# A change to a kernel

A Trainium2 kernel in raw Bass. Each change is traced through the code before it is run; then its result is given, and at the end why.

## The inputs

From the reference program:

~~~python
D_MODEL = 1024
BATCH = 1
SEQ = 256
DEPTH = 1
DEC_BATCH = 8
DEC_SEQ = 16
PAST_LEN = 128
CHUNK = 64
MIX_WIDTH = D_MODEL
HEAD_DIM = 64
ATTN_WIDTH = MIX_WIDTH // 2
ATTN_HEADS = ATTN_WIDTH // HEAD_DIM
CONV_DIM = MIX_WIDTH - ATTN_WIDTH
CONV_GROUPS = CONV_DIM // HEAD_DIM
CONV_K = 3
PROJ_COLS = 3 * ATTN_WIDTH + ATTN_HEADS + 3 * CONV_DIM
Q_BLOCK = 128
N_GROUPS = 4
EXPERTS_PER_GROUP = 8
TOP_K_IN_GROUP = 2
D_EXPERT = 256
RMS_EPS = 1e-6
FORGET_BIAS_INIT = 3.0
kernel_name = "hybrid_fox_shortconv_hiermoe_stream_step"
_drawn_inputs = setup_inputs
def setup_inputs(seed: int = 0) -> dict:
    key = jax.random.key(seed)
    ks = jax.random.split(key, 20)
    nrm = jax.random.normal
    f32 = jnp.float32
    return {
        "x_prompt": nrm(ks[0], (BATCH, SEQ, D_MODEL), f32),
        "x_sample": nrm(ks[1], (DEC_BATCH, DEC_SEQ, D_MODEL), f32),
        "cache_k": nrm(ks[2], (DEPTH, DEC_BATCH, PAST_LEN, ATTN_HEADS, HEAD_DIM), f32),
        "cache_v": nrm(ks[3], (DEPTH, DEC_BATCH, PAST_LEN, ATTN_HEADS, HEAD_DIM), f32),
        "cache_logf": jax.nn.log_sigmoid(FORGET_BIAS_INIT + nrm(ks[4], (DEPTH, DEC_BATCH, PAST_LEN, ATTN_HEADS), f32)),
        "state_conv": nrm(ks[5], (DEPTH, DEC_BATCH, CONV_K - 1, CONV_DIM), f32),
        "norm_mix_g": 1.0 + 0.02 * nrm(ks[6], (DEPTH, D_MODEL), f32),
        "w_in": nrm(ks[7], (DEPTH, D_MODEL, PROJ_COLS), f32) * D_MODEL ** -0.5,
        "b_forget": FORGET_BIAS_INIT + 0.5 * nrm(ks[8], (DEPTH, ATTN_HEADS), f32),
        "conv_w": nrm(ks[9], (DEPTH, CONV_K, CONV_DIM), f32) * CONV_K ** -0.5,
        "norm_attn_g": 1.0 + 0.02 * nrm(ks[10], (DEPTH, ATTN_WIDTH), f32),
        "norm_conv_g": 1.0 + 0.02 * nrm(ks[11], (DEPTH, CONV_DIM), f32),
        "w_out": nrm(ks[12], (DEPTH, MIX_WIDTH, D_MODEL), f32) * MIX_WIDTH ** -0.5,
        "norm_ffn_g": 1.0 + 0.02 * nrm(ks[13], (DEPTH, D_MODEL), f32),
        "w_router_group": nrm(ks[14], (DEPTH, D_MODEL, N_GROUPS), f32) * D_MODEL ** -0.5,
        "b_router_group": 0.01 * nrm(ks[15], (DEPTH, N_GROUPS), f32),
        "w_router_expert": nrm(ks[16], (DEPTH, N_GROUPS, D_MODEL, EXPERTS_PER_GROUP), f32) * D_MODEL ** -0.5,
        "b_router_expert": 0.01 * nrm(ks[17], (DEPTH, N_GROUPS, EXPERTS_PER_GROUP), f32),
        "w_expert_gate_up": nrm(ks[18], (DEPTH, N_GROUPS, EXPERTS_PER_GROUP, D_MODEL, 2 * D_EXPERT), f32) * D_MODEL ** -0.5,
        "w_expert_down": nrm(ks[19], (DEPTH, N_GROUPS, EXPERTS_PER_GROUP, D_EXPERT, D_MODEL), f32) * D_EXPERT ** -0.5,
        "norm_final_g": 1.0 + 0.02 * nrm(jax.random.fold_in(key, 99), (D_MODEL,), f32),
    }
def setup_inputs(seed=0):
    import zlib
    import numpy as np
    out = dict(_drawn_inputs(seed))
    spreads = {}
    factors = {'norm_attn_g': 11.781,
     'norm_conv_g': 11.954,
     'b_router_group': 64.0,
     'b_router_expert': 33.192,
     'norm_final_g': 8.105,
     'norm_ffn_g': 5.068}
    for name, (base, spread) in spreads.items():
        noise = np.random.default_rng([zlib.crc32(name.encode()), seed]).standard_normal(out[name].shape)
        drawn = base * np.exp(spread * noise) if base else spread * noise
        out[name] = __import__('jax').numpy.asarray(drawn.astype(out[name].dtype))
    for name, factor in factors.items():
        out[name] = (out[name] * factor).astype(out[name].dtype)
    return out
~~~

## The kernel

This version passes the check below. Parts that the changes do not touch are left out, as marked.

~~~python
import concourse.bass as bass
from concourse import mybir
from contextlib import ExitStack
P = 128
D = 1024
KT = D // P
SEQ = 256
NB = 8
NQ = 16
PAST = 128
H = 8
HD = 64
A = H * HD
C = D - A
CT = C // P
NTOK = SEQ + NB * NQ
TT = NTOK // P
# ... lines 18 to 23 left out
EPS = 1e-6
NEG = -1.0e30
SLOTS = 32
WIDE = 4
LIST = NTOK
PAIRS = 2 * NTOK
QUADS = E // WIDE
HALF_K = KT // 2
FAR = 1.0e6
# ... lines 33 to 39 stand in the diff
    i32 = mybir.dt.int32
    u32 = mybir.dt.uint32
# ... lines 42 to 48 stand in the diff
    ctx = ExitStack()
    with ctx:
        def sb(name, shape, dt=f32):
            return ctx.enter_context(nc.sbuf_tensor(name, shape, dt))
        def sem(name):
            return ctx.enter_context(nc.semaphore(name))
        gu_ring = sb("gu_ring", [P, RING, KT * 2 * F])
        dn_ring = sb("dn_ring", [P, RING, FT * D])
# ... lines 57 to 61 left out
            "C": dn_ring[:, 0:2, :].rearrange("p r (k n) -> p (r k) n", n=C),
            "h": dn_ring[:, 2:4, :].rearrange("p r (k n) -> p (r k) n", n=C),
        }
        wo = [gu_ring[:, 0, :].rearrange("p (c n) -> p c n", c=CT),
# ... lines 66 to 72 stand in the diff
        key_rows = r_xs[:, D:D + 2 * NTOK].rearrange("p (c t) -> p c t", c=2)
        pickT0 = r_xs[:, D + 2 * NTOK:D + 3 * NTOK]
        pickT = r_xs[:, D + 3 * NTOK:D + 4 * NTOK]
        r_xT = sb("r_xT", [P, KT * NTOK])
        xT = r_xT[:, :].rearrange("p (k t) -> p k t", k=KT)
        x2T = r_xT[:, 0:TT * D].rearrange("p (t k q) -> p t k q", t=TT, k=KT)
        xgT = [r_xT[:, D * i:D * (i + 1)].rearrange("p (k s) -> p k s", k=KT) for i in range(2)]
        yo = [r_xT[:, D * t:D * (t + 1)] for t in range(TT)]
        r_qz = sb("r_qz", [P, H * NTOK])
        qz = r_qz[:, 0:H * SEQ].rearrange("p (h t) -> p h t", h=H)
        qs = r_qz[:, H * SEQ:].rearrange("p (c b s q) -> p c b s q", c=CT, b=NB, s=2)
        xn2 = r_qz[:, 0:TT * D].rearrange("p (t d) -> p t d", t=TT)
        r_kT = sb("r_kT", [P, CT, NTOK])
# ... lines 86 to 88 left out
        BT = sb("BT", [P, CT, NTOK])
        oB = sb("oB", [P, CT, NTOK])
        r_U = sb("r_U", [P, CT * (SEQ + 2 + NB * (NQ + 2))])
        Up = r_U[:, 0:CT * (SEQ + 2)].rearrange("p (c t) -> p c t", c=CT)
        Us = r_U[:, CT * (SEQ + 2):].rearrange("p (c b t) -> p c b t", c=CT, b=NB)
        sqB = r_U[:, 0:CT * NTOK].rearrange("p (c t) -> p c t", c=CT)
        sqA = BT
        oT = sb("oT", [P, CT, NTOK])
        r_kc = sb("r_kc", [P, 2, 512])
        krow = [r_kc[:, i, :] for i in range(2)]
        kc = [r_kc[:, i, :].rearrange("p (c s) -> p c s", c=CT) for i in range(2)]
        r_sc = sb("r_sc", [P, 512])
        scores = [r_sc[:, 256 * i:256 * (i + 1)] for i in range(2)]
# ... lines 102 to 108 stand in the diff
        pick = [BT_flat[:, NTOK * i:NTOK * (i + 1)].rearrange("p (t s) -> p t s", t=TT) for i in range(2)]
        pick0 = BT_flat[:, 2 * NTOK:3 * NTOK].rearrange("p (t s) -> p t s", t=TT)
        ranked = BT_flat[:, 3 * NTOK:3 * NTOK + 2 * TT * SLOTS].rearrange("p (c t s) -> p c t s", c=2, t=TT)
        slot_no = r_U[:, D:D + P]
        tmpc = sb("tmpc", [P, NTOK])
        gbc = r_U[:, 0:D]
        ident = sb("ident", [P, P])
# ... lines 116 to 122 left out
        iota_q = sb("iota_q", [P, NQ])
        iota_e = sb("iota_e", [P, E])
        tok_id = sb("tok_id", [P, TT])
        pid = sb("pid", [P, 1], i32)
        pmod_i = sb("pmod_i", [P, 1], i32)
# ... lines 128 to 141 stand in the diff
        lfc = sb("lfc", [P, NB, H])
        lf = sb("lf", [P, TT, H])
        fa = sb("fa", [P, TT, H])
        fb = sb("fb", [P, TT, H])
        fz = sb("fz", [P, TT, H])
# ... lines 147 to 151 left out
        cq_s = sb("cq_s", [P, NB])
# ... lines 153 to 155 left out
        ss = sb("ss", [P, 6])
        nv = sb("nv", [P, 9])
        nln = sb("nln", [P, 9])
        nr0 = sb("nr0", [P, 9])
        nt = sb("nt", [P, 9])
        rs1 = sb("rs1", [P, TT])
# ... lines 162 to 212 left out
        banks = [ctx.enter_context(nc.psum_tensor(f"bank{i}", [P, 512], f32)) for i in range(8)]
        bT, bG, bS, bO = banks[0:2], banks[2:4], banks[4:6], banks[6:8]
        bC = [bG[1], bS[1]]
# ... lines 216 to 223 stand in the diff
        ld_cv = [sem(f"ld_cv{i}") for i in range(4)]
        consts = sem("consts")
# ... lines 226 to 234 stand in the diff
        g_evac_act = sem("g_evac_act")
        g_evac_dve = sem("g_evac_dve")
        qz_zero = sem("qz_zero")
        f_full = sem("f_full")
        fz_done = sem("fz_done")
        sp_done = sem("sp_done")
# ... lines 241 to 317 left out
        y2_done = sem("y2_done")
        nv3_done = sem("nv3_done")
        nr3_done = sem("nr3_done")
# ... lines 321 to 327 stand in the diff
        first_oB = 3 * CT + 4
        jobs_at[first_oB - 1] = [("ssB",), ("ssA", 0)]
        for i, keys in enumerate((
# ... lines 331 to 339 left out
        for ct in range(CT):
            late.setdefault(at["B", ct] + 1, []).append(("conv", ct))
# ... lines 342 to 373 left out
        g_kinds = [("q", ct) for ct in range(CT)] + [("k", ct) for ct in range(CT)] + [("v", t) for t in range(TT)]
        g_kinds += [key for n in sorted(jobs_at) for key in jobs_at[n] if key[0] != "x2"]
        g_of = {key: j for j, key in enumerate(g_kinds)}
# ... lines 377 to 386 left out
            return (n % H, n // H) if n < 2 * H else (None, n - 2 * H)
        block = ctx.enter_context(nc.Block())
        @block.sync
# ... lines 390 to 408 stand in the diff
            sp.dma_start(wr[:, :, 0:G], a["w_router_group"].rearrange("(p k) g -> p k g", k=KT)).then_inc(ld_rt, 16)
            for gi in range(G):
                sp.dma_start(wr[:, :, G + gi * EG:G + (gi + 1) * EG],
                             a["w_router_expert"][gi].rearrange("(p k) e -> p k e", k=KT)).then_inc(ld_rt, 16)
            sp.dma_start(br[:, 0:G], a["b_router_group"].partition_broadcast(P)).then_inc(ld_rt, 16)
            sp.dma_start(br[:, G:G + E], a["b_router_expert"].partition_broadcast(P)).then_inc(ld_rt, 16)
# ... lines 415 to 417 left out
            def load_up(n, h, half):
                ks = slice(half * HALF_K * 2 * F, (half + 1) * HALF_K * 2 * F)
# ... lines 420 to 429 left out
            sp.dma_start(gbc, a["norm_ffn_g"].partition_broadcast(P)).then_inc(ld_gain, 16)
            for b in range(4, NB):
                sp.wait_ge(t_full, t_kc[b - 4] + 1)
# ... lines 433 to 455 left out
                    e = sp.value_load(ov_regs[0:1, bass.ds(i, 1)], min_val=0, max_val=E - 1)
                    sp.dma_start(gu_ring[:, 0, :], w_gu[e]).then_inc(ov_w, 16)
                    sp.dma_start(dn_ring[:, 0, :].rearrange("p (j n) -> p j n", j=FT), w_dn[e]).then_inc(ov_w, 16)
# ... lines 459 to 464 stand in the diff
            g.affine_select(out=ident[:, :], in_=ident[:, :], compare_op=ALU.not_equal, fill=1.0, base=0,
                            pattern=[[-1, P]], channel_multiplier=1).then_inc(consts, 1)
            g.affine_select(out=t_le[:, :], in_=ones[:, :], compare_op=ALU.is_ge, fill=0.0, base=0,
                            pattern=[[1, P]], channel_multiplier=-1).then_inc(consts, 1)
            g.affine_select(out=t_lt[:, :], in_=ones[:, :], compare_op=ALU.is_ge, fill=0.0, base=-1,
                            pattern=[[1, P]], channel_multiplier=-1).then_inc(consts, 1)
            g.affine_select(out=t_gt[:, :], in_=ones[:, :], compare_op=ALU.is_ge, fill=0.0, base=-1,
                            pattern=[[-1, P]], channel_multiplier=1).then_inc(consts, 1)
            g.memset(causal[:, :], 0.0).then_inc(consts, 1)
            pool.wait_ge(consts, 7)
            g.affine_select(out=t_str[:, :].rearrange("p (b q) -> p b q", b=NB),
                            in_=t_le[:, :].rearrange("p (b q) -> p b q", b=NB), compare_op=ALU.is_ge, fill=0.0,
                            base=0, pattern=[[-NQ, NB], [0, NQ]], channel_multiplier=1).then_inc(consts, 1)
            g.affine_select(out=causal[:, :], in_=causal[:, :], compare_op=ALU.is_ge, fill=NEG, base=0,
                            pattern=[[-1, P]], channel_multiplier=1).then_inc(consts, 1)
            g.affine_select(out=of_stream[:, :], in_=ones[:, 0:NB], compare_op=ALU.is_ge, fill=0.0, base=0,
                            pattern=[[-NQ, NB]], channel_multiplier=1).then_inc(consts, 1)
            pool.wait_ge(consts, 10)
            g.affine_select(out=of_stream[:, :], in_=of_stream[:, :], compare_op=ALU.is_ge, fill=0.0, base=NQ - 1,
                            pattern=[[NQ, NB]], channel_multiplier=-1).then_inc(consts, 1)
            g.iota(iota_q[:, :], [[1, NQ]], base=0, channel_multiplier=0,
                   allow_small_or_imprecise_dtypes=True).then_inc(consts, 1)
            g.iota(iota_e[:, :], [[1, E]], base=0, channel_multiplier=0,
                   allow_small_or_imprecise_dtypes=True).then_inc(consts, 1)
            g.iota(tok_id[:, :], [[P, TT]], base=0, channel_multiplier=1,
                   allow_small_or_imprecise_dtypes=True).then_inc(consts, 1)
            g.iota(pid[:, :], [[0, 1]], base=0, channel_multiplier=1).then_inc(consts, 1)
            g.iota(slot_id[:, :], [[P, QUADS]], base=0, channel_multiplier=1,
                   allow_small_or_imprecise_dtypes=True).then_inc(consts, 1)
            g.memset(nc_p[:, :], 0.0).then_inc(consts, 1)
            g.memset(r_qz[:, :], 0.0).then_inc(qz_zero, 1)
# ... lines 496 to 501 stand in the diff
                pool.dma_start(kdst, krow[t % 2]).then_inc(st_krow[t % 2], 16)
            pool.wait_ge(lf_done, 1)
            pool.dma_start(o["lf_p"].rearrange("(t p) h -> p t h", p=P), lf[:, 0:QT, :]).then_inc(st_out, 16)
# ... lines 505 to 509 left out
            def gains(o_part, sq, gain, k):
# ... lines 511 to 513 left out
                g.tensor_tensor(o_part, o_part, gain.unsqueeze(2).to_broadcast([P, CT, w]), ALU.mult).then_inc(gain_done, 1)
            def gains_a(t):
                pool.wait_ge(o_evac, UNITS if t == TT - 1 else (t + 1) * H)
                ts = slice(t * P, (t + 1) * P)
                gains(oT[:, :, ts], sqA[:, :, ts], gA, t + 2)
            def spread_lf(b):
# ... lines 520 to 529 stand in the diff
            spread_lf(2)
            spread_lf(3)
            gains_a(1)
            for b in range(4, NB):
# ... lines 534 to 537 left out
            pool.wait_ge(t_evac, T_LAST + 1)
            pool.dma_start(o["conv_p"], last_row[0:2, :]).then_inc(st_out, 16)
            pool.dma_start(o["conv_s"], last_row[2:2 + 2 * NB, :]).then_inc(st_out, 16)
# ... lines 541 to 544 left out
        def _(act):
            s = nc.scalar
            chain = [0]
            def link(ins):
# ... lines 549 to 573 stand in the diff
                if kind == "q":
                    if n == 0:
                        act.wait_ge(qz_zero, 1)
                    for half in range(2):
                        rows = slice(half * HD, (half + 1) * HD)
                        s.activation(qz[rows, 2 * n + half, :], bank[rows, 0:SEQ], ACT.Copy, scale=HD ** -0.5)
                        ins = s.activation(qs[rows, n, :, half, :], bank[rows, SEQ:NTOK].rearrange("p (b q) -> p b q", b=NB),
                                           ACT.Copy, scale=HD ** -0.5)
                elif kind == "v":
                    ins = s.activation(V[:, n, :], bank[:, :], ACT.Copy)
                else:
# ... lines 585 to 592 stand in the diff
                    act.wait_ge(st_krow[t % 2], 16)
                s.activation(krow[t % 2], bT[(T_K + t) % 2][:, :], ACT.Copy).then_inc(t_evac, 1)
            for t in range(TT):
                g_copy(2 * CT + t)
            def estimate(key):
                if key[0] == "nr2":
                    act.wait_ge(nv2_done, key[1] + 1)
                    cs = slice(6 + key[1], 7 + key[1])
                else:
                    act.wait_ge(*g_place[g_of[key]])
                    cs = slice(TT, 2 * TT) if key == ("ssB",) else slice(key[1], key[1] + 1)
                link(s.activation(nln[:, cs], nv[:, cs], ACT.Ln))
                s.activation(nr0[:, cs], nln[:, cs], ACT.Exp, scale=-0.5).then_inc(nr_done, 1)
            def square(t):
                act.wait_ge(*g_place[g_of["oA", t, 1]])
                s.activation(x2T[:, t, :, :].rearrange("p k q -> p (k q)"), X[:, t, :], ACT.Square, accum_out=ss[:, TT + t:TT + t + 1]).then_inc(ss2_done, 1)
            def x2_evac(t):
                act.wait_ge(ss2_done, t + 1)
                for half in range(2):
                    j = t_x2[t] + half
                    act.wait_ge(t_full, j + 1)
                    s.activation(x2T[:, t, 4 * half:4 * half + 4, :], bT[j % 2][:, :].rearrange("p (k q) -> p k q", k=4),
                                 ACT.Copy).then_inc(t_evac, 1)
            def scale_rows(t):
                act.wait_ge(rs2_done, t + 1)
                act.wait_ge(t_full, t_x2[t] + 2)
                s.activation(xn2[:, t, :], xn2[:, t, :], ACT.Copy, scale=rs2[:, t:t + 1]).then_inc(xn2_scaled, 1)
            for n in range(UNITS + 3):
# ... lines 621 to 625 left out
                if 2 * H <= n + 1 < UNITS:
                    b = n + 1 - 2 * H
                    j = t_kc[b]
                    act.wait_ge(t_full, j + 1)
# ... lines 630 to 633 left out
                    s.activation(kc[b % 2], bT[j % 2][:, :].rearrange("p (c s) -> p c s", c=CT), ACT.Copy).then_inc(t_evac, 1)
                if n < UNITS:
# ... lines 636 to 640 left out
                    s.activation(probs[n % 2][:, 0:w], scores[n % 2][:, 0:w], ACT.Exp, bias=nmax[:, n % 2:n % 2 + 1],
                                 accum_out=psum_[:, n % 2:n % 2 + 1]).then_inc(exp_done, 1)
# ... lines 643 to 648 left out
                if 0 <= n - 1 < UNITS:
# ... lines 650 to 652 left out
                    act.wait_ge(t_full, t_p[m] + 1)
                    if m >= 2:
                        act.wait_ge(pv_full, m - 1)
                    s.activation(pT[m % 2][:, 0:w], bT[t_p[m] % 2][:, 0:w], ACT.Copy).then_inc(t_evac, 1)
            act.wait_ge(t_full, T_LAST + 1)
            s.activation(last_row, bT[T_LAST % 2][0:2 + 2 * NB, :], ACT.Copy).then_inc(t_evac, 1)
# ... lines 659 to 664 left out
            act.dma_start(gbc, a["norm_final_g"].partition_broadcast(P)).then_inc(ld_gain, 16)
            act.wait_ge(oh_done, TT)
            s.activation(ge[:, :, :], ge[:, :, :], ACT.Exp).then_inc(gexp_done, 1)
            s.activation(wd[:, :], wd[:, :], ACT.Exp).then_inc(gexp_done, 1)
            def rows_evac(n):
                for half in range(2):
# ... lines 671 to 673 left out
                    s.activation(xgT[n % 2][:, 4 * half:4 * half + 4, :], bT[half][:, :].rearrange("p (k q) -> p k q", k=4),
                                 ACT.Copy).then_inc(xgt_evac, 1)
            def gate_exp(n):
# ... lines 677 to 679 left out
                s.activation(glu[n % 2][:, 0:F], bG[0][:, 0:F], ACT.Exp, scale=-1.0).then_inc(gexp, 1)
            def step(n):
# ... lines 682 to 686 left out
                s.activation(hT[:, :, :], bS[0][:, 0:FT * P].rearrange("p (j q) -> p j q", j=FT), ACT.Copy).then_inc(ht_evac, 1)
# ... lines 688 to 692 left out
                s.activation(y_rows[:, 0:512], bO[0][:, :], ACT.Copy, scale=w_all[:, n:n + 1]).then_inc(y_evac_a, 1)
# ... lines 694 to 705 left out
            with act.If(n_ov > 0):
                with act.Fori(0, n_ov) as i:
# ... lines 708 to 713 left out
                    s.activation(glu[0][0:SLOTS, 0:F], bG[0][0:SLOTS, 0:F], ACT.Exp, scale=-1.0).then_inc(ov_ex, 1)
                    act.wait_ge(ov_ht, i + 1)
                    s.activation(hT[:, :, 0:SLOTS], bS[0][:, 0:FT * SLOTS].rearrange("p (j q) -> p j q", j=FT), ACT.Copy).then_inc(ov_he, 1)
# ... lines 717 to 719 left out
                    s.activation(y_rows[0:SLOTS, 0:512], bO[0][0:SLOTS, :], ACT.Copy, scale=w_ov[0:SLOTS, :]).then_inc(y_evac_a, 1)
            act.wait_ge(y2_done, 1)
            for t in range(TT):
                s.activation(yo[t], X[:, t, :], ACT.Square, accum_out=ss[:, t:t + 1]).then_inc(ss3_done, 1)
            act.wait_ge(nv3_done, 1)
            link(s.activation(nln[:, 0:TT], nv[:, 0:TT], ACT.Ln))
            s.activation(nr0[:, 0:TT], nln[:, 0:TT], ACT.Exp, scale=-0.5).then_inc(nr3_done, 1)
# ... lines 727 to 731 left out
        def _(dve):
            v = nc.vector
            chain = [0]
            def link(ins):
                chain[0] += 1
                ins.then_inc(dve_chain, 1)
                dve.wait_ge(dve_chain, chain[0])
            def inv_sqrt(out, n0, n1, done, count, ready=None):
                dve.wait_ge(done, count)
                link(v.tensor_tensor(nt[:, n0:n1], nr0[:, n0:n1], nr0[:, n0:n1], ALU.mult))
                link(v.tensor_tensor(nt[:, n0:n1], nt[:, n0:n1], nv[:, n0:n1], ALU.mult))
                link(v.tensor_scalar(nt[:, n0:n1], nt[:, n0:n1], -0.5, 1.5, ALU.mult, ALU.add))
                ins = v.tensor_tensor(out, nt[:, n0:n1], nr0[:, n0:n1], ALU.mult)
                if ready is None:
# ... lines 746 to 765 stand in the diff
            v.scalar_tensor_tensor(lf[:, :, :], fz[:, :, :], 0.0, fa[:, :, :], ALU.min, ALU.subtract).then_inc(lf_done, 1)
            dve.wait_ge(decay_full, 1)
            link(v.tensor_copy(cum[:, :, :], bS[1][:, 0:TT * H].rearrange("p (t h) -> p t h", t=TT)))
            v.tensor_single_scalar(nc_p[0:H, :], bS[1][0:H, 32:32 + SEQ], -1.0, ALU.mult)
            v.tensor_single_scalar(lfn[:, :, :], lf[:, QT, :].unsqueeze(2).to_broadcast([P, H, NQ]), -1.0, ALU.mult)
            v.tensor_tensor(cmul[:, :, :], same_q[:, :].unsqueeze(1).to_broadcast([P, H, NQ]),
                            cum[:, QT, :].unsqueeze(2).to_broadcast([P, H, NQ]), ALU.mult).then_inc(cmul_done, 1)
            dve.wait_ge(cq_full, 1)
            v.tensor_copy(cq_s[:, :], bS[0][:, 0:NB]).then_inc(decay_done, 1)
            dve.wait_ge(decay_done, 1)
            def softmax_max(n):
                hd, q = unit(n)
                sc, bank = scores[n % 2], bS[n % 2]
# ... lines 779 to 781 left out
                if hd is None:
                    cq = cq_s[:, q:q + 1]
                    v.tensor_scalar(sc[:, 0:PAST], bank[:, 0:PAST], cq, None, ALU.add)
# ... lines 785 to 795 left out
            def softmax_norm(n):
# ... lines 797 to 800 left out
                if n >= 2:
                    dve.wait_ge(t_full, t_p[n - 2] + 1)
# ... lines 803 to 810 left out
            def out_evac_unit(n):
# ... lines 812 to 814 left out
                if hd is None:
                    for half in range(2):
                        rows = slice(half * HD, (half + 1) * HD)
                        src = bank[rows, 0:CT * 2 * NQ].rearrange("p (c s q) -> p c s q", c=CT, s=2)[:, :, half, :]
                        ins = v.tensor_copy(oT[rows, :, SEQ + q * NQ:SEQ + (q + 1) * NQ], src)
                else:
                    rows = slice((hd % 2) * HD, (hd % 2 + 1) * HD)
                    ins = v.tensor_copy(oT[rows, hd // 2, q * P:(q + 1) * P], bank[rows, 0:P])
                ins.then_inc(o_evac, 1)
            def conv_in(j):
                ct = g_kinds[j][1]
                bank = bG[j % 2]
                dve.wait_ge(*g_place[g_of["C", ct]])
                dve.wait_ge(g_full, j + 1)
                v.tensor_tensor(Up[:, ct, 2:2 + SEQ], bank[:, 0:SEQ], oB[:, ct, 0:SEQ], ALU.mult)
                v.tensor_tensor(Us[:, ct, :, 2:2 + NQ], bank[:, SEQ:NTOK].rearrange("p (b q) -> p b q", b=NB),
                                oB[:, ct, SEQ:NTOK].rearrange("p (b q) -> p b q", b=NB), ALU.mult).then_inc(g_evac_dve, 1)
# ... lines 832 to 835 left out
            def conv(ct):
                dve.wait_ge(*g_place[g_of["B", ct]])
# ... lines 838 to 845 left out
                v.tensor_tensor(oB[:, ct, :], tmpc[:, :], BT[:, ct, :], ALU.mult).then_inc(conv_done, 1)
# ... lines 847 to 874 left out
            def nv2(t):
                dve.wait_ge(ss2_done, t + 1)
                v.tensor_scalar(nv[:, 6 + t:7 + t], ss[:, TT + t:TT + t + 1], 1.0 / D, EPS, ALU.mult, ALU.add).then_inc(nv2_done, 1)
# ... lines 878 to 887 left out
            def route(t):
# ... lines 889 to 904 left out
                v.tensor_tensor(ohs[:, t, :], oh[:, 0, t, :], oh[:, 1, t, :], ALU.add).then_inc(oh_done, 1)
# ... lines 906 to 960 left out
            v.tensor_copy(cnt[:, :], bS[0][:, 0:E]).then_inc(key_done, 1)
# ... lines 962 to 990 left out
            v.tensor_copy(w_all[:, :], bS[0][:, 0:QUADS]).then_inc(w_done, 1)
# ... lines 992 to 1004 left out
            def overflow_regs():
                dve.wait_ge(ovr_full, 1)
                v.tensor_copy(ov_base[:, :], bS[0][:, 3 * OVROWS:4 * OVROWS])
                v.tensor_copy(ov_regs[:, :], bS[0][0:1, 0:3 * OVROWS]).then_inc(ovr_regs, 1)
            def swiglu(n):
# ... lines 1010 to 1013 left out
                v.reciprocal(gl[:, 0:F], gl[:, 0:F]).then_inc(glu_c, 1)
# ... lines 1015 to 1020 left out
            def turned(n):
# ... lines 1022 to 1025 left out
                v.tensor_scalar(pickT0, key_rows[:, 0, :], slot_id[:, n:n + 1], None, ALU.is_equal).then_inc(turned_c, 1)
                dve.wait_ge(turned_c, n + 1)
                v.scalar_tensor_tensor(pickT, key_rows[:, 1, :], slot_id[:, n:n + 1], pickT0, ALU.is_equal, ALU.add).then_inc(turned_done, 1)
            def add_rows(n):
                if n:
                    dve.wait_ge(c_evac, 2 * TT * n)
                for i in range(2 * TT):
# ... lines 1033 to 1035 left out
                    v.tensor_tensor(X[:, t, cs], X[:, t, cs], bC[j % 2][:, :], ALU.add).then_inc(c_evac, 1)
            def step(n):
# ... lines 1038 to 1043 left out
                v.tensor_scalar(y_rows[:, 512:D], bO[1][:, :], w_all[:, n:n + 1], None, ALU.mult).then_inc(y_evac_d, 1)
# ... lines 1045 to 1057 left out
            with dve.If(n_ov > 0):
                with dve.Fori(0, n_ov) as i:
# ... lines 1060 to 1067 left out
                    v.tensor_tensor(pick[0][:, :, 0:SLOTS], ranked[:, 0, :, :], ranked[:, 1, :, :], ALU.add).then_inc(ov_pick, 1)
                    dve.wait_ge(ov_no, i + 1)
                    v.tensor_copy(w_ov[0:SLOTS, :], bS[0][0:SLOTS, 0:1])
                    v.tensor_copy(pickT[0:SLOTS, :], bS[1][0:SLOTS, 0:NTOK]).then_inc(ov_idx, 1)
# ... lines 1072 to 1075 left out
                    v.reciprocal(gl[:, 0:F], gl[:, 0:F]).then_inc(ov_c, 1)
# ... lines 1077 to 1082 left out
                    v.tensor_scalar(y_rows[0:SLOTS, 512:D], bO[1][0:SLOTS, :], w_ov[0:SLOTS, :], None, ALU.mult).then_inc(y_evac_d, 1)
                    for m in range(2 * TT):
# ... lines 1085 to 1087 left out
                        v.tensor_tensor(X[:, t, cs], X[:, t, cs], bC[m % 2][:, :], ALU.add).then_inc(c_evac, 1)
# ... lines 1089 to 1092 left out
            v.tensor_scalar(nv[:, 0:TT], ss[:, 0:TT], 1.0 / D, EPS, ALU.mult, ALU.add).then_inc(nv3_done, 1)
            for t in range(TT):
                v.tensor_tensor(X[:, t, :], X[:, t, :], gbc, ALU.mult).then_inc(y3_done, 1)
            dve.wait_ge(y3_done, TT)
            inv_sqrt(rs3[:, :], 0, TT, nr3_done, 1)
            for t in range(TT):
                v.tensor_scalar(yo[t], X[:, t, :], rs3[:, t:t + 1], None, ALU.mult).then_inc(out_done, 1)
        @block.tensor
        def _(pe):
            te = nc.tensor
            def mm(out, lhsT, rhs, start=True, stop=True, **kw):
                return te.matmul(out, lhsT, rhs, start=start, stop=stop, **kw)
            def t_bank(j):
                if j >= 2:
                    pe.wait_ge(t_evac, j - 1)
                return bT[j % 2]
            def project(j):
                kind, n = g_kinds[j]
                if j >= 2:
                    pe.wait_ge(*g_place[j - 2])
                bank = bG[j % 2]
# ... lines 1114 to 1145 stand in the diff
                if t == 0:
                    pe.wait_ge(*g_place[2 * CT - 1])
                for ct in range(CT):
                    ins = te.transpose(bank[:, ct * P:(ct + 1) * P], kT[:, ct, t * P:(t + 1) * P], ident[:, :])
                ins.then_inc(t_full, 1)
            pe.wait_ge(consts, CONSTS)
            pe.wait_ge(lf_done, 1)
            tri = [t_le, t_le, t_str]
            for t in range(TT):
                mm(bS[1][:, t * H:(t + 1) * H], tri[t][:, :], lf[:, t, :], True, t != 1)
                if t == 1:
                    mm(bS[1][:, H:2 * H], ones[:, :], lf[:, 0, :], False, True)
            for t in range(QT):
                dst = bS[1][0:H, 32 + t * P:32 + (t + 1) * P]
                mm(dst, lf[:, t, :], tri[t][:, :], True, t != 1)
                if t == 1:
                    ins = mm(dst, lf[:, 0, :], ones[:, :], False, True)
# ... lines 1163 to 1166 left out
            mm(bS[0][:, 0:NB], cmul[:, :, :].rearrange("p h q -> p (h q)"), of_stream[:, :]).then_inc(cq_full, 1)
            def scores_of(n):
# ... lines 1169 to 1174 left out
                if hd is None:
                    b = q
                    new = slice(SEQ + b * NQ, SEQ + (b + 1) * NQ)
                    pe.wait_ge(t_evac, t_kc[b] + 1)
# ... lines 1179 to 1183 left out
                    for c in range(CT):
                        rows = slice(2 * NQ * c, 2 * NQ * (c + 1))
# ... lines 1186 to 1193 left out
            def probs_transpose(n):
# ... lines 1195 to 1200 left out
                ins.then_inc(t_full, 1)
            def weighted_values(n):
                hd, q = unit(n)
                bank = bO[n % 2]
                pe.wait_ge(t_evac, t_p[n] + 1)
# ... lines 1206 to 1215 left out
                else:
                    rows = slice((hd % 2) * HD, (hd % 2 + 1) * HD)
# ... lines 1218 to 1238 left out
            def x2_transpose(t):
                pe.wait_ge(xn2_done, t + 1)
                for half in range(2):
# ... lines 1242 to 1245 left out
                    ins.then_inc(t_full, 1)
            def router(key):
# ... lines 1248 to 1250 left out
                pe.wait_ge(t_evac, t_x2[t] + 2)
# ... lines 1252 to 1265 left out
            for n in range(UNITS + 3):
                if 2 * H <= n + 1 < UNITS:
# ... lines 1268 to 1272 left out
                    ins.then_inc(t_full, 1)
# ... lines 1274 to 1285 left out
            ins.then_inc(t_full, 1)
            for key in AFTER:
                job(key)
            pe.wait_ge(t_evac, t_jobs)
# ... lines 1290 to 1307 left out
            def gate_up(n):
                if n >= 1:
                    pe.wait_ge(glu_done, n)
                for half in range(2):
# ... lines 1312 to 1314 left out
                    for k in range(half * HALF_K, (half + 1) * HALF_K):
                        for h in range(WIDE):
                            rows = slice(h * SLOTS, (h + 1) * SLOTS)
# ... lines 1318 to 1328 left out
            def down(n):
# ... lines 1330 to 1334 left out
                for half, evac, done in ((0, y_evac_a, y_half), (1, y_evac_d, y_full)):
                    if n >= 1:
                        pe.wait_ge(evac, n)
                    for j in range(FT):
                        for h in range(WIDE):
                            rows = slice(h * SLOTS, (h + 1) * SLOTS)
# ... lines 1341 to 1343 left out
            def combine(n):
                pe.wait_ge(turned_done, n + 1)
                for i in range(2 * TT):
# ... lines 1347 to 1351 left out
                    mm(bC[j % 2][:, :], pickT[:, t * P:(t + 1) * P], y_rows[:, half * 512:(half + 1) * 512]).then_inc(c_full, 1)
# ... lines 1353 to 1362 left out
            def overflow_turn():
# ... lines 1364 to 1367 left out
                mm(bS[0][:, 3 * OVROWS:4 * OVROWS], ovr[0:OVROWS, 1:2].to_broadcast([OVROWS, P]), ident[0:OVROWS, 0:OVROWS]).then_inc(ovr_full, 1)
# ... lines 1369 to 1376 left out
            for h in range(WIDE):
                rows = slice(h * SLOTS, (h + 1) * SLOTS)
# ... lines 1379 to 1388 left out
            with pe.If(n_ov > 0):
                with pe.Fori(0, n_ov) as i:
# ... lines 1391 to 1423 left out
                    for m in range(2 * TT):
# ... lines 1425 to 1427 left out
                        mm(bC[m % 2][:, :], pickT[0:SLOTS, t * P:(t + 1) * P], y_rows[0:SLOTS, half * 512:(half + 1) * 512]).then_inc(c_full, 1)
# ... lines 1429 to 1441 left out
def kernel(**inputs):
# ... lines 1443 to 1447 left out
    rows = [np.asarray(inputs["x_prompt"]).reshape(SEQ, D), np.asarray(inputs["x_sample"]).reshape(NB * NQ, D)]
# ... lines 1449 to 1460 left out
~~~

## The check

Each version is built for the chip and then run in the instruction-level simulator with its race detector on. The run must end, and the outputs must be finite and agree with the reference within bounds. A version can fail by a data race, a semaphore race, a deadlock, NaN or inf, wrong values, a read of memory that it has not written, or a refusal by the build. The simulator fills memory that was never written with NaN and refuses most reads of bytes that still belong to an earlier tile. The race detector takes semaphore waits and drains, with what follows from them, as order. Queue order serves between TensorE's matmuls and transposes, except in the row-tile case below; on another engine it does not order a compute instruction's write after an earlier compute instruction's read, whatever the distance. It also counts as data races, when nothing orders them, two engines on one PSUM bank and 32-partition quadrant, reads included; two matmuls from different row tiles of one tiling mode into one bank and quadrant; and two Pool instructions in which different Q7 cores both read or both write the same 16 partitions, the cores being counted from each operand's start partition. A wait on an engine's compute instruction covers its earlier compute instructions. Most reads of SBUF or PSUM bytes last written under another tensor's name are refused, padding included.

## Change 1, to the kernel above

~~~diff
--- before.py
+++ after.py
@@ -33,7 +33,8 @@
 RING = 4
 MAXOV = PAIRS // SLOTS
 OVROWS = 16 * -(-(MAXOV + 1) // 16)
-CONSTS = 20
+CONSTS = 21
+FIRST_K = (2, 3, 0, 1, 4, 5, 6, 7)
 UNITS = 2 * H + NB
 def build(nc, a, o):
     f32 = mybir.dt.float32
@@ -42,7 +43,7 @@
     ALU = mybir.AluOpType
     ACT = mybir.ActivationFunctionType
     AX = mybir.AxisListType.X
-    w_in = a["w_in"].rearrange("(p k) n -> p k n", k=KT)
+    w_in = a["w_in"].rearrange("(k p) n -> p k n", p=P)
     w_gu = a["w_expert_gate_up"].rearrange("e (p k) n -> e p (k n)", k=KT)
     w_dn = a["w_expert_down"].rearrange("e (j p) n -> e p j n", p=P)
     cols = {"q": 0, "k": A, "v": 2 * A, "f": 3 * A, "B": 3 * A + H, "C": 3 * A + H + C, "h": 3 * A + H + 2 * C}
@@ -66,7 +67,7 @@
               gu_ring[:, 1, :].rearrange("p (c n) -> p c n", c=CT)]
         X = sb("X", [P, TT, D])
         r_xs = sb("r_xs", [P, 4096])
-        xs = r_xs[:, 0:TT * D].rearrange("p (t k q) -> p t k q", t=TT, k=KT)
+        xs = r_xs[:, 0:TT * D].rearrange("p (t d) -> p t d", t=TT)
         ck = [r_xs[:, 512 * i:512 * i + 512] for i in range(4)]
         cv = [r_xs[:, 2048 + 512 * i:2048 + 512 * i + 512] for i in range(4)]
         y_rows = r_xs[:, 0:D]
@@ -102,7 +103,7 @@
         last_row = r_sc[0:2 + 2 * NB, :]
         r_pr = sb("r_pr", [P, 512])
         probs = [r_pr[:, 256 * i:256 * (i + 1)] for i in range(2)]
-        small = r_pr[0:5 * CT, 0:P]
+        small = r_pr[0:5 * CT + KT, 0:P]
         pnorm = [sb(f"pnorm{i}", [P, 256]) for i in range(2)]
         pT = [sb(f"pT{i}", [P, 256]) for i in range(2)]
         BT_flat = BT[:, :, :].rearrange("p c t -> p (c t)")
@@ -128,14 +129,19 @@
         pmod = sb("pmod", [P, 1])
         same_q = sb("same_q", [P, NQ])
         of_stream = sb("of_stream", [P, NB])
-        gmix = sb("gmix", [P, KT])
-        smallT = sb("smallT", [P, 5 * CT])
+        smallT = sb("smallT", [P, 5 * CT + KT])
+        gmix = smallT[:, 5 * CT:5 * CT + KT]
+        sel_h = sb("sel_h", [P, H])
+        eps_col = sb("eps_col", [P, 1])
+        warm = sb("warm", [P, 1])
+        rs_row = tmpc
+        f_part = tmpc
         gA = smallT[:, 0:CT]
         gB = smallT[:, CT:2 * CT]
         cw = smallT[:, 2 * CT:5 * CT].rearrange("p (i c) -> p i c", i=3)
         state = krow[0][0:2 * NB, :]
         last = sb("last", [P, CT, 2 + 2 * NB])
-        wf = sb("wf", [P, KT, H])
+        wf = r_U[:, 2:2 + KT * 32].rearrange("p (k h) -> p k h", k=KT)
         bf = sb("bf", [P, H])
         wr = sb("wr", [P, KT, G + E])
         br = sb("br", [P, G + E])
@@ -216,8 +222,8 @@
         ld_x = [sem(f"ld_x{t}") for t in range(TT)]
         ld_chunk = {c: sem(f"ld_{c}") for c in "qkvBCh"}
         ld_wo = [sem("ld_woA"), sem("ld_woB")]
-        ld_gmix = sem("ld_gmix")
         ld_small = sem("ld_small")
+        ld_f = sem("ld_f")
         ld_rt = sem("ld_rt")
         ld_gain = sem("ld_gain")
         ld_ck = [sem(f"ld_ck{i}") for i in range(4)]
@@ -226,9 +232,19 @@
         act_chain = sem("act_chain")
         dve_chain = sem("dve_chain")
         ss1_done = sem("ss1_done")
-        nv1_done = sem("nv1_done")
+        eps_set = sem("eps_set")
         nr1_done = sem("nr1_done")
-        xs_done = sem("xs_done")
+        warm_done = sem("warm_done")
+        rs1_done = sem("rs1_done")
+        x_turned = sem("x_turned")
+        small_full = sem("small_full")
+        small_evac = sem("small_evac")
+        row_full = sem("row_full")
+        row_evac = sem("row_evac")
+        xT_done = sem("xT_done")
+        sel_done = sem("sel_done")
+        f_half = sem("f_half")
+        f_half_evac = sem("f_half_evac")
         t_full = sem("t_full")
         t_evac = sem("t_evac")
         g_full = sem("g_full")
@@ -321,7 +337,7 @@
         out_done = sem("out_done")
         y3_done = sem("y3_done")
         st_y = sem("st_y")
-        T_X, T_SMALL, T_STATE, T_K = 0, KT, KT + 1, KT + 2
+        T_K = 0
         jobs_at = {}
         for f in range(3 * CT):
             jobs_at.setdefault(1 + f, []).append(("ChB"[f % 3], f // 3))
@@ -390,19 +406,13 @@
         def _(sp):
             for t in range(TT):
                 sp.dma_start(X[:, t, :], a["x"][t * P:(t + 1) * P, :]).then_inc(ld_x[t], 16)
-                if t == 0:
-                    sp.dma_start(gmix[:, :], a["norm_mix_g"].rearrange("(p k) -> p k", k=KT)).then_inc(ld_gmix, 16)
-            sp.dma_start(wf[:, :, :], w_in[:, :, cols["f"]:cols["f"] + H]).then_inc(ld_small, 16)
             for c in "qkvChB":
                 sp.dma_start(chunk[c], w_in[:, :, cols[c]:cols[c] + 512]).then_inc(ld_chunk[c], 16)
                 if c == "q":
-                    sp.dma_start(bf[:, :], a["b_forget"].partition_broadcast(P)).then_inc(ld_small, 16)
-                    sp.dma_start(small[0:CT, :], a["norm_attn_g"].rearrange("(c p) -> c p", p=P)).then_inc(ld_small, 16)
-                    sp.dma_start(small[CT:2 * CT, :], a["norm_conv_g"].rearrange("(c p) -> c p", p=P)).then_inc(ld_small, 16)
-                    sp.dma_start(small[2 * CT:5 * CT, :], a["conv_w"].rearrange("i (c p) -> (i c) p", p=P)).then_inc(ld_small, 16)
-                    sp.dma_start(state, a["state_conv"]).then_inc(ld_small, 16)
-                    sp.dma_start(lfc[:, :, :], a["cache_logf"].rearrange("b s h -> s b h")).then_inc(ld_small, 16)
-            sp.wait_ge(t_full, T_X + KT)
+                    sp.dma_start(wf[:, :, 0:H], w_in[:, :, cols["f"]:cols["f"] + H]).then_inc(ld_f, 16)
+                    sp.dma_start(bf[:, :], a["b_forget"].partition_broadcast(P)).then_inc(ld_f, 16)
+                    sp.dma_start(lfc[:, :, :], a["cache_logf"].rearrange("b s h -> s b h")).then_inc(ld_f, 16)
+            sp.wait_ge(ss1_done, TT)
             for b in range(4):
                 sp.dma_start(ck[b], a["cache_k"][b]).then_inc(ld_ck[b], 16)
                 sp.dma_start(cv[b], a["cache_v"][b]).then_inc(ld_cv[b], 16)
@@ -459,6 +469,7 @@
         @block.gpsimd
         def _(pool):
             g = nc.gpsimd
+            g.memset(eps_col[:, :], EPS).then_inc(eps_set, 1)
             g.memset(ident[:, :], 0.0).then_inc(consts, 1)
             g.memset(ones[:, :], 1.0).then_inc(consts, 1)
             pool.wait_ge(consts, 2)
@@ -496,6 +507,7 @@
             g.memset(pnorm[0][:, :], 0.0).then_inc(consts, 1)
             g.memset(pnorm[1][:, :], 0.0).then_inc(consts, 1)
             g.memset(Up[:, :, 0:2], 0.0).then_inc(consts, 1)
+            g.memset(wf[:, :, H:32], 0.0).then_inc(consts, 1)
             for t in range(TT):
                 kdst = o["k_p"][t * P:(t + 1) * P, :] if t < QT else o["k_s"]
                 pool.wait_ge(t_evac, T_K + t + 1)
@@ -520,10 +532,10 @@
                 if b >= 2:
                     pool.wait_ge(s_full, 2 * H + b - 1)
                 g.tensor_copy(lfx[b % 2][:, :, :], lfc[:, b, :].unsqueeze(2).to_broadcast([P, H, NQ])).then_inc(lfx_done, 1)
-            pool.wait_ge(ld_small, 7 * 16)
+            pool.wait_ge(ld_f, 3 * 16)
             spread_lf(0)
             spread_lf(1)
-            pool.wait_ge(t_evac, T_SMALL + 1)
+            pool.wait_ge(small_evac, 2)
             pool.wait_ge(conv_done, CT)
             gains(oB[:, :, :], sqB[:, :, :], gB, 1)
             gains_a(0)
@@ -549,25 +561,26 @@
                 chain[0] += 1
                 ins.then_inc(act_chain, 1)
                 act.wait_ge(act_chain, chain[0])
+            act.wait_ge(eps_set, 1)
+            s.activation(warm[:, :], eps_col[:, :], ACT.Sqrt).then_inc(warm_done, 1)
+            act.dma_start(small[5 * CT:5 * CT + KT, :], a["norm_mix_g"].rearrange("(k p) -> k p", p=P)).then_inc(ld_small, 16)
+            act.dma_start(small[0:CT, :], a["norm_attn_g"].rearrange("(c p) -> c p", p=P)).then_inc(ld_small, 16)
+            act.dma_start(small[CT:2 * CT, :], a["norm_conv_g"].rearrange("(c p) -> c p", p=P)).then_inc(ld_small, 16)
+            act.dma_start(small[2 * CT:5 * CT, :], a["conv_w"].rearrange("i (c p) -> (i c) p", p=P)).then_inc(ld_small, 16)
+            act.dma_start(state, a["state_conv"]).then_inc(ld_small, 16)
             for t in range(TT):
                 act.wait_ge(ld_x[t], 16)
-                s.activation(xs[:, t, :, :].rearrange("p k q -> p (k q)"), X[:, t, :], ACT.Square,
-                             accum_out=ss[:, t:t + 1]).then_inc(ss1_done, 1)
-            act.wait_ge(nv1_done, 1)
-            link(s.activation(nln[:, 0:TT], nv[:, 0:TT], ACT.Ln))
-            s.activation(nr0[:, 0:TT], nln[:, 0:TT], ACT.Exp, scale=-0.5).then_inc(nr1_done, 1)
-            act.wait_ge(ld_gmix, 16)
-            for k in range(KT):
-                act.wait_ge(t_full, T_X + k + 1)
-                s.activation(xT[:, k, :], bT[(T_X + k) % 2][:, 0:NTOK], ACT.Copy, scale=gmix[:, k:k + 1]).then_inc(t_evac, 1)
-            act.wait_ge(t_full, T_SMALL + 1)
-            s.activation(smallT[:, :], bT[T_SMALL % 2][:, 0:5 * CT], ACT.Copy).then_inc(t_evac, 1)
-            act.wait_ge(t_full, T_STATE + 1)
-            s.activation(Us[:, :, :, 0:2], bT[T_STATE % 2][:, 0:CT * 2 * NB].rearrange("p (c b i) -> p c b i", c=CT, b=NB),
-                         ACT.Copy).then_inc(t_evac, 1)
-            act.wait_ge(fz_done, 1)
-            link(s.activation(fb[:, :, :], fa[:, :, :], ACT.Exp, scale=-1.0))
-            s.activation(fa[:, :, :], fb[:, :, :], ACT.Ln, bias=1.0).then_inc(sp_done, 1)
+                s.activation(xs[:, t, :], X[:, t, :], ACT.Square, accum_out=ss[:, t:t + 1]).then_inc(ss1_done, 1)
+            act.wait_ge(ss1_done, TT)
+            s.activation(nln[:, 0:TT], ss[:, 0:TT], ACT.Sqrt, scale=1.0 / D, bias=eps_col[:, 0:1]).then_inc(nr1_done, 1)
+            act.wait_ge(small_full, 1)
+            s.activation(smallT[:, :], banks[3][:, NTOK:NTOK + 5 * CT + KT], ACT.Copy).then_inc(small_evac, 1)
+            act.wait_ge(small_full, 2)
+            s.activation(Us[:, :, :, 0:2], banks[5][:, NTOK:NTOK + CT * 2 * NB].rearrange("p (c b i) -> p c b i", c=CT, b=NB),
+                         ACT.Copy).then_inc(small_evac, 1)
+            act.wait_ge(row_full, 1)
+            for t in range(TT):
+                s.activation(rs_row[:, t * P:(t + 1) * P], banks[t][:, NTOK:NTOK + P], ACT.Copy).then_inc(row_evac, 1)
             def g_copy(j):
                 (kind, n), bank = g_kinds[j], bG[j % 2]
                 act.wait_ge(g_full, j + 1)
@@ -585,8 +598,18 @@
                     dst = {"k": kT, "C": oB, "B": BT}[kind]
                     ins = s.activation(dst[:, n, :], bank[:, 0:NTOK], ACT.Copy)
                 ins.then_inc(g_evac_act, 1)
-            for j in range(2 * CT):
+            for j in range(CT):
                 g_copy(j)
+            act.wait_ge(xT_done, KT)
+            act.wait_ge(f_half, 1)
+            s.activation(f_part[:, :], bS[0][:, 0:NTOK], ACT.Copy).then_inc(f_half_evac, 1)
+            g_copy(CT)
+            g_copy(CT + 1)
+            act.wait_ge(fz_done, 1)
+            link(s.activation(fb[:, :, :], fa[:, :, :], ACT.Exp, scale=-1.0))
+            s.activation(fa[:, :, :], fb[:, :, :], ACT.Ln, bias=1.0).then_inc(sp_done, 1)
+            g_copy(CT + 2)
+            g_copy(CT + 3)
             for t in range(TT):
                 act.wait_ge(t_full, T_K + t + 1)
                 if t >= 2:
@@ -746,20 +769,30 @@
                     link(ins)
                 else:
                     ins.then_inc(ready, 1)
+            dve.wait_ge(ss1_done, TT)
+            v.tensor_scalar(nv[:, 0:TT], ss[:, 0:TT], 1.0 / D, EPS, ALU.mult, ALU.add)
+            dve.wait_ge(nr1_done, 1)
+            link(v.reciprocal(nr0[:, 0:TT], nln[:, 0:TT]))
+            link(v.tensor_tensor(nt[:, 0:TT], nr0[:, 0:TT], nr0[:, 0:TT], ALU.mult))
+            link(v.tensor_tensor(nt[:, 0:TT], nt[:, 0:TT], nv[:, 0:TT], ALU.mult))
+            link(v.tensor_scalar(nt[:, 0:TT], nt[:, 0:TT], -0.5, 1.5, ALU.mult, ALU.add))
+            v.tensor_tensor(rs1[:, :], nt[:, 0:TT], nr0[:, 0:TT], ALU.mult).then_inc(rs1_done, 1)
+            dve.wait_ge(small_evac, 2)
+            dve.wait_ge(row_evac, TT)
+            for k in FIRST_K:
+                v.scalar_tensor_tensor(xT[:, k, :], banks[k][:, 0:NTOK], gmix[:, k:k + 1], rs_row[:, :], ALU.mult, ALU.mult).then_inc(xT_done, 1)
             dve.wait_ge(consts, CONSTS)
+            link(v.tensor_single_scalar(pmod_i[:, :], pid[:, :], 31, ALU.bitwise_and))
+            link(v.tensor_copy(pmod[:, :], pmod_i[:, :]))
+            link(v.tensor_scalar(sel_h[:, :], iota_q[:, 0:H], pmod[:, 0:1], None, ALU.is_equal))
             link(v.tensor_single_scalar(pmod_i[:, :], pid[:, :], NQ - 1, ALU.bitwise_and))
             link(v.tensor_copy(pmod[:, :], pmod_i[:, :]))
             link(v.tensor_scalar(causal_s[:, :], iota_q[:, :], pmod[:, 0:1], NEG, ALU.is_gt, ALU.mult))
-            link(v.tensor_scalar(same_q[:, :], iota_q[:, :], pmod[:, 0:1], None, ALU.is_equal))
-            dve.wait_ge(ss1_done, TT)
-            v.tensor_scalar(nv[:, 0:TT], ss[:, 0:TT], 1.0 / D, EPS, ALU.mult, ALU.add).then_inc(nv1_done, 1)
-            inv_sqrt(rs1[:, :], 0, TT, nr1_done, 1)
-            for t in range(TT):
-                v.tensor_scalar(xs[:, t, :, :], X[:, t, :].rearrange("p (q k) -> p k q", k=KT), rs1[:, t:t + 1], None,
-                                ALU.mult).then_inc(xs_done, 1)
-            dve.wait_ge(ld_small, 7 * 16)
+            v.tensor_scalar(same_q[:, :], iota_q[:, :], pmod[:, 0:1], None, ALU.is_equal).then_inc(sel_done, 1)
+            dve.wait_ge(sel_done, 1)
+            dve.wait_ge(ld_f, 3 * 16)
             dve.wait_ge(f_full, 1)
-            link(v.tensor_tensor(fz[:, :, :], bS[0][:, 0:TT * H].rearrange("p (t h) -> p t h", t=TT),
+            link(v.tensor_tensor(fz[:, :, :], bS[1][:, 0:TT * H].rearrange("p (t h) -> p t h", t=TT),
                                  bf[:, :].unsqueeze(1).to_broadcast([P, TT, H]), ALU.add))
             v.scalar_tensor_tensor(fa[:, :, :], fz[:, :, :], -1.0, fz[:, :, :], ALU.mult, ALU.max).then_inc(fz_done, 1)
             dve.wait_ge(sp_done, 1)
@@ -1114,32 +1147,45 @@
                 if n == 0:
                     pe.wait_ge(ld_chunk[kind], 16)
                 w = chunk[kind]
-                for k in range(KT):
+                for i, k in enumerate(FIRST_K):
+                    if j == 0:
+                        pe.wait_ge(xT_done, i + 1)
                     if kind == "v":
-                        ins = mm(bank[:, :], xT[:, k, n * P:(n + 1) * P], w[:, k, :], k == 0, k == KT - 1)
+                        ins = mm(bank[:, :], xT[:, k, n * P:(n + 1) * P], w[:, k, :], i == 0, i == KT - 1)
                     else:
-                        ins = mm(bank[:, 0:NTOK], w[:, k, n * P:(n + 1) * P], xT[:, k, :], k == 0, k == KT - 1)
+                        ins = mm(bank[:, 0:NTOK], w[:, k, n * P:(n + 1) * P], xT[:, k, :], i == 0, i == KT - 1)
                 ins.then_inc(g_full, 1)
             pe.wait_ge(consts, 3)
-            pe.wait_ge(xs_done, TT)
+            for t in range(TT):
+                pe.wait_ge(ld_x[t], 16)
+                for k in range(KT):
+                    ins = te.transpose(banks[k][:, t * P:(t + 1) * P], X[:, t, k * P:(k + 1) * P], ident[:, :])
+                if t == 1:
+                    pe.wait_ge(ld_small, 5 * 16)
+                    te.transpose(banks[3][:, NTOK:NTOK + 5 * CT + KT], small, ident[0:5 * CT + KT, 0:5 * CT + KT]).then_inc(small_full, 1)
+                    for ct in range(CT):
+                        ins = te.transpose(banks[5][:, NTOK + ct * 2 * NB:NTOK + (ct + 1) * 2 * NB], state[:, ct * P:(ct + 1) * P],
+                                           ident[0:2 * NB, 0:2 * NB])
+            ins.then_inc(small_full, 1)
+            pe.wait_ge(rs1_done, 1)
+            for t in range(TT):
+                ins = mm(banks[t][:, NTOK:NTOK + P], rs1[:, t:t + 1].to_broadcast([P, P]), ident[:, :])
+            ins.then_inc(row_full, 1)
+            for j in range(CT):
+                project(j)
+            pe.wait_ge(consts, CONSTS)
+            pe.wait_ge(ld_f, 3 * 16)
             for k in range(KT):
-                bank = t_bank(T_X + k)
-                for t in range(TT):
-                    ins = te.transpose(bank[:, t * P:(t + 1) * P], xs[:, t, k, :], ident[:, :])
-                ins.then_inc(t_full, 1)
-            pe.wait_ge(ld_small, 7 * 16)
-            te.transpose(t_bank(T_SMALL)[:, 0:5 * CT], small, ident[0:5 * CT, 0:5 * CT]).then_inc(t_full, 1)
-            bank = t_bank(T_STATE)
-            for ct in range(CT):
-                ins = te.transpose(bank[:, ct * 2 * NB:(ct + 1) * 2 * NB], state[:, ct * P:(ct + 1) * P],
-                                   ident[0:2 * NB, 0:2 * NB])
-            ins.then_inc(t_full, 1)
-            pe.wait_ge(t_evac, T_X + KT)
-            for t in range(TT):
-                for k in range(KT):
-                    ins = mm(bS[0][:, t * H:(t + 1) * H], xT[:, k, t * P:(t + 1) * P], wf[:, k, :], k == 0, k == KT - 1)
+                rows = slice((k % 4) * 32, (k % 4 + 1) * 32)
+                ins = mm(bS[0][rows, 0:NTOK], wf[:, k, :], xT[:, k, :], k < 4, k >= 4)
+            ins.then_inc(f_half, 1)
+            project(CT)
+            pe.wait_ge(f_half_evac, 1)
+            pe.wait_ge(sel_done, 1)
+            for t in range(TT):
+                ins = mm(bS[1][:, t * H:(t + 1) * H], f_part[:, t * P:(t + 1) * P], sel_h[:, :])
             ins.then_inc(f_full, 1)
-            for j in range(2 * CT):
+            for j in range(CT + 1, 2 * CT):
                 project(j)
             for t in range(TT):
                 bank = t_bank(T_K + t)
~~~

### Trace

1. The hunks, in order. Bank names: `bT` = banks 0,1; `bG` = 2,3; `bS` = 4,5; `bO` = 6,7. TT = 3, KT = 8, CT = 4, NTOK = 384.
- `CONSTS` 20 → 21; new order `FIRST_K`.
- `w_in` rows are split `(k p)` instead of `(p k)`.
- `xs` becomes a plain [P, 3, 1024] view, now only the output of Square.
- `small` grows to 28 partitions.
- `smallT` grows to 28 columns and holds `gmix`; new `sel_h`, `eps_col`, `warm`; `rs_row` and `f_part` alias `tmpc`; `wf` moves to `r_U[:, 2:258]`.
- `ld_gmix`, `nv1_done`, `xs_done` go; `ld_f`, `small_full`, `small_evac`, `row_full`, `row_evac`, `xT_done`, `sel_done`, `f_half`, `f_half_evac` and others come.
- `T_K` = 0.
- SP: three loads on `ld_f`; the cache loads wait on `ss1_done`.
- Pool: memsets of `eps_col` and `wf[:, :, 8:32]`; waits renamed.
- ACT: five small loads, Sqrt, copies out of banks 3, 5, 0, 1, 2; later the `f_part` copy from bank 4.
- DVE: `rs1`, evacuation of all eight banks into `xT`, `sel_h`, `fz` read from bank 5.
- PE: transposes into all eight banks, row-broadcast matmuls, forget logits in two stages.

2. Counts. `consts`: two memsets (2), four selects (6), `causal` (7), three selects (10), one more (11), five iotas (16), `nc_p` (17), two `pnorm` (19), `Up` (20), `wf` (21). This equals `CONSTS`. `ld_small` gets five DMAs and is waited at `5 * 16`; `ld_f` gets three and is waited at `3 * 16`. Both waits are full totals.

3. PE opening loop, run by hand.
- t = 0: after `ld_x[0]`, eight transposes write columns 0:128 of banks 0 to 7.
- t = 1: columns 128:256 of banks 0 to 7. Then `te.transpose(banks[3][:, NTOK:NTOK + 5 * CT + KT], small, ...).then_inc(small_full, 1)` writes bank 3, columns 384:412, and `small_full` becomes 1. Four `state` transposes write bank 5, columns 384:448, with no increment.
- t = 2: the only wait is `pe.wait_ge(ld_x[2], 16)`. Eight transposes write columns 256:384 of banks 0 to 7. At k = 3 this is bank 3, on all 128 partitions.
- After the loop, `ins.then_inc(small_full, 1)` sits on the k = 7 transpose of t = 2, so `small_full` = 2 covers the whole loop.

4. Is ACT's first PSUM read kept apart from the t = 2 write to bank 3? The lines are `act.wait_ge(small_full, 1)` and `s.activation(smallT[:, :], banks[3][:, NTOK:NTOK + 5 * CT + KT], ACT.Copy)`, again 128 partitions. The waits that precede it on ACT are `eps_set`, `ld_x[0..2]`, `ss1_done` and `small_full >= 1`. The last covers PE up to the `small` transpose, which is issued before the t = 2 transposes. So the read is not ordered after the write to `banks[3][:, 256:384]`. In the other direction, PE has no wait on `small_evac`, or on anything from ACT, between the `small` transpose and t = 2. Its next wait, `rs1_done`, comes after the loop. The columns differ (384:412 against 256:384), but the Trainium skill, "PSUM — Partial Sum Buffer", states that two engines on one bank and quadrant collide even at disjoint columns, and the check counts such a pair as a data race. A TensorE write and a ScalarE read of bank 3 are unordered in all four quadrants.

5. The second copy reads bank 5 after `small_full >= 2`, which covers the t = 2 write to bank 5 at k = 5. PE next writes bank 5 for the forget logits, after `xT_done` = 8, which follows `small_evac` = 2. Closed. A wait of 1 on `small_full` is met first by the earlier matmul, since the Trainium skill, "TensorE: Matmul & The Clock Gate", states that matmuls finish in program order; no ambiguity arises on that semaphore.

6. `rs1` chain. `nln` is written after `act.wait_ge(ss1_done, TT)`; `eps_col` is covered by `eps_set`. On DVE the write of `nv` has no link, but the `link` on the following reciprocal covers earlier DVE instructions before `nv` is read. The row matmuls write columns 384:512 of banks 0 to 2 after `rs1_done`; ACT reads them after `row_full`; DVE reads the banks after `row_evac` = 3 and `small_evac` = 2. The `scalar_tensor_tensor` has one PSUM input, which is legal.

7. `project(0)` writes bank 2 at i = 0 after `xT_done >= 1`, which is the evacuation of k = 2 = `FIRST_K[0]`. At i = 2 it needs `xT[:, 0]` and waits for 3; at i = 7 it waits for 8. `project(1)` then writes bank 3 with all evacuations done. With `T_K` = 0, `t_bank(0)` and `t_bank(1)` have no wait, and banks 0 and 1 were released through the same `xT_done` = 8.

8. Forget logits. k = 0..3 start groups in partitions 0:32, 32:64, 64:96, 96:128 of bank 4, and k = 4..7 accumulate there. Each start clears bits only in its own quadrant. `wf` columns 0:8 come from the DMA, 8:32 from the memset, and PE waits on `ld_f` and `consts` = 21. `sel_h[p, h]` is 1 where p mod 32 = h, so the second matmul adds the four partial sums. `wf` covers `r_U` 2:258; the `Up` memset touches 0:2 and 258:260, outside it. `conv_in` overwrites it only after a later `g_full`. `f_part` overwrites `rs_row` after `act.wait_ge(xT_done, KT)`. Bank 5 is rewritten by the decay matmuls after `lf_done`, which follows the `fz` read.

9. Layout. Bank k holds features 128k..128k+127; `w_in` and `gmix` both use `(k p)`. They agree. The definitions of `chunk` are partly left out.

10. Removed waits and progress. The cache loads overwrite `xs`, whose last access is Square, covered by `ss1_done` = 3. `krow[0]` overwrites `state` after `t_full >= 1`, later on PE than the `state` transposes. ACT's wait on `fz_done` needs `f_full`, which PE raises after `project(4)` and `f_half_evac`; ACT issues that copy before `g_copy(4)`. No cycle forms. The new SBUF tensors add under 100 bytes per partition, and `wf` and `gmix` free more.

11. Weighing. Counts, values, aliases and progress hold on the printed lines, and no new operand breaks a stated hardware rule. One fault stands, from step 4: the ScalarE read of bank 3 behind `small_full >= 1` and the t = 2, k = 3 transpose into bank 3 have no semaphore between them either way. The missing order does not depend on timing, and it lies in the first phase of the kernel. The run is expected to stop there with a PSUM bank conflict reported as a data race.

Verdict before the run: it fails with a data race (chance of passing: 5 in 100).

### Result

The version failed with a data race.

~~~text
PsumBankConflict: PSUM bank conflict (core 0): Activation READ(bank3) and the earlier PE WRITE(bank3) both use PSUM bank 3, partitions 0-31, and nothing orders them: the earlier instruction is PE instruction #25 and engine Activation is only synchronized with PE instructions through #17.
Prior Instruction I-2047 :  PE Matmult out=[dt.float32@bank3_set+256:[[512, 128], [1, 128]]] in=[dt.float32@ident_set:[[128, 128], [1, 128]], dt.float32@X_set+2432:[[3072, 128], [1, 128]]] start_tensor_calc=True stop_tensor_calc=True is_transpose=True tile_size=(128, 128) tile_position=(0, 0) 
Current Instruction I-375 : ACT Activation wait:S[small_full]>=1 out=[dt.float32@smallT_set:[[28, 128], [1, 28]]] in=[dt.float32@bank3_set+384:[[512, 128], [1, 28]], 0, 1, 0] func=ActivationFunctionType.Copy  update:S[small_evac]++1
~~~

## Trying a fix

Step 4 found this fault. ACT's read of `bank3_set+384` waits for `small_full` >= 1, which reaches only PE instruction #17, the `small` transpose; PE #25, writing `bank3_set+256`, is the t = 2, k = 3 transpose. Waiting for 2 covers the whole loop.

~~~diff
--- before.py
+++ after.py
@@ -574,5 +574,5 @@
             act.wait_ge(ss1_done, TT)
             s.activation(nln[:, 0:TT], ss[:, 0:TT], ACT.Sqrt, scale=1.0 / D, bias=eps_col[:, 0:1]).then_inc(nr1_done, 1)
-            act.wait_ge(small_full, 1)
+            act.wait_ge(small_full, 2)
             s.activation(smallT[:, :], banks[3][:, NTOK:NTOK + 5 * CT + KT], ACT.Copy).then_inc(small_evac, 1)
             act.wait_ge(small_full, 2)
~~~

The second increment of `small_full` sits on the last transpose of the loop, so the bank 3 read follows every PE write there. PE writes bank 3 again only in `project(1)`, behind `xT_done` = 8, which follows both copies. No cycle arises, because the loop waits only for loads and `consts`. The remaining risk is a second fault hidden behind this early stop, or in left-out lines; the bank handovers traced in steps 5 to 8 make that unlikely. Chance of passing: 87 in 100.

The patched version passed the check.

The pass confirms the missing order as the fault, in the simulator only, since the patched version was not run on a chip. The patch cures it: `small_full` >= 2 follows the t = 2, k = 3 write. The `smallT` copy can no longer overlap k = 4 to 7. With the first wait left at 1, moving the `small` and `state` transposes together after the loop should also serve; moving `small` alone would not, because the t = 2, k = 7 transpose would then raise `small_full` to 1 before it. The forecast's "only in `project(1)`" is wrong: later odd `project` calls write bank 3 too.

## Why change 1 failed

The deciding rule comes from the Trainium skill, "PSUM — Partial Sum Buffer": two engines must not use one bank and quadrant together, even at disjoint columns. Before the change, `t_full` and `t_evac`, through `t_bank`, guarded this copy.

A chip is exposed too (not run): if the two overlap in time, that page reports a collision error and, mostly, wrong data for the reader, here the gains and `cw`.

The trace in hindsight. Step 4 decided it and named both accesses.

Step 4 says "Its next wait, `rs1_done`"; PE's next wait after the `small` transpose is `ld_x[2]`, as step 3 has it, a DMA semaphore that gives no order with ACT. Step 8 says the `Up` memset "touches 0:2 and 258:260"; it also touches 516:518 and 774:776, outside `wf` as well.

Steps 9 and 10 rested partly on left-out lines (`chunk`, `g_place`). The patched version keeps that code and passes in the simulator. The trace named no second fault.

To carry over. When a small result is packed into spare columns of a PSUM bank that a matmul or transpose loop is still filling, check that every loop write to that bank and quadrant is ordered against a reader on another engine: either the semaphore count the reader waits for is reached only after the write, or the write waits for the read to finish. Disjoint columns in one bank and quadrant do not separate two engines.
